# A change to a kernel

A Trainium2 kernel in raw Bass. Each change is traced through the code before it is run; then its result is given, and at the end why.

## The inputs

From the reference program:

~~~python
D_MODEL = 1024
BATCH = 1
SEQ = 256
DEPTH = 2
GRID_W = 64
CTX_LEN = 256
EPS = 1e-6
CONV_DIM = 512
CONV_WIDTH = 31
MLSTM_HEADS = 4
MLSTM_QK = 64
MLSTM_V = 128
MLSTM_CHUNK = 64
AB_SIZES = (CONV_DIM, CONV_DIM, MLSTM_HEADS * MLSTM_QK, MLSTM_HEADS * MLSTM_QK,
            MLSTM_HEADS * MLSTM_V, MLSTM_HEADS * MLSTM_V, 4 * MLSTM_HEADS)
AB_IN = sum(AB_SIZES)
AB_OUT = CONV_DIM + MLSTM_HEADS * MLSTM_V
MLA_HEADS = 16
MLA_Q_LORA = 512
MLA_KV_LORA = 256
MLA_NOPE = 64
MLA_ROPE = 32
MLA_V = 64
MLA_QK = MLA_NOPE + MLA_ROPE
MLA_IN = MLA_Q_LORA + MLA_KV_LORA + MLA_ROPE
ROPE_BASE = 10000.0
ATTN_BLOCK = 128
FFN_DIM = 2816
FFN_CONV_WIDTH = 3
HEAD_DIM = 64
ROPE_THETA = 10000.0
SWA_HEADS = 16
SWA_KV_HEADS = 4
SWA_WINDOW = 128
SWA_BLOCK = 128
SWA_Q = SWA_HEADS * HEAD_DIM
SWA_KV = SWA_KV_HEADS * HEAD_DIM
SWA_IN = SWA_Q + 2 * SWA_KV
NSA_HEADS = 16
NSA_KV_HEADS = 4
CMP_LEN = 32
CMP_STRIDE = 16
CMP_HIDDEN = 256
SEL_BLOCK = 64
SEL_TOPN = 16
NSA_WINDOW = 512
def setup_inputs(seed=0):
    out = dict(first_inputs(seed))
    for name, value in second_inputs(seed + 1).items():
        if name != "x":
            out[name + "_2"] = value
    return out
def setup_inputs(seed=0):
    import zlib
    import numpy as np
    out = dict(_drawn_inputs(seed))
    spreads = {}
    factors = {'ab_conv_b': 6.993,
     'ab_ln_b': 8.0,
     'ab_head_gain': 3.324,
     'mla_q_norm': 7.595,
     'mla_kv_norm': 4.507,
     'mla_q_gain': 8.0,
     'mla_k_gain': 8.0,
     'ffn_conv_b': 6.928,
     'a_sinks_2': 22.32,
     'b_cmp_pos_k_2': 8.0,
     'b_cmp_pos_v_2': 3.825,
     'b_cmp_k_w1_2': 4.328,
     'b_cmp_k_w2_2': 3.83}
    for name, (base, spread) in spreads.items():
        noise = np.random.default_rng([zlib.crc32(name.encode()), seed]).standard_normal(out[name].shape)
        drawn = base * np.exp(spread * noise) if base else spread * noise
        out[name] = jnp.asarray(drawn.astype(out[name].dtype))
    for name, factor in factors.items():
        out[name] = (out[name] * factor).astype(out[name].dtype)
    return out
~~~

## The kernel

This version passes the check below. Parts that the changes do not touch are left out, as marked.

~~~python
import math
import numpy as np
import concourse.bass as bass
from concourse import mybir
from concourse.alu_op_type import AluOpType as ALU
F32 = mybir.dt.float32
F32R = mybir.dt.float32r
BF16 = mybir.dt.bfloat16
U32 = mybir.dt.uint32
ACT = mybir.ActivationFunctionType
AX = mybir.AxisListType
P = 128
D = 1024
KD = D // P
T = 256
TT = T // P
NTOK = 2 * T
# ... lines 18 to 29 left out
NEXP = 8
# ... lines 31 to 38 left out
SLOT = 2048
UNIT = KD * P
DUNIT = 256
UPS = SLOT // UNIT
DPS = SLOT // DUNIT
DQ = D // DUNIT
PLAN = [
    ("ada0", 24), ("ab", 11), ("ada1", 24), ("ab_out", 4),
    ("ffn0_up", FC), ("ffn0_down", FC * DQ // DPS),
    ("mla_in", 3), ("mla_uq", 3), ("mla_ukv", 2), ("mla_out", 4),
    ("ffn1_up", FC), ("ffn1_down", FC * DQ // DPS),
    ("swa_in", 6), ("swa_out", 4),
    ("swiglu_up", F2), ("swiglu_down", F2 * DQ // DPS),
    ("nsa_in", 10), ("nsa_cmp", 4), ("nsa_out", 4),
    ("moe", NEXP * (F2 + F2 * DQ // DPS)),
]
BASE = {}
NSLOT = 0
for _name, _count in PLAN:
    BASE[_name] = NSLOT
# ... lines 59 to 73 left out
for _name, _count in TABLE:
    COL[_name] = (NTAB, _count)
    NTAB += _count
NRES = COL["causal"][0]
ARENA = 21280
def program(nc, stream, table, x_in, out, upto=None):
    ctx_sems = {}
    def sem(name):
        if name not in ctx_sems:
            ctx_sems[name] = nc.alloc_semaphore(name)
        return ctx_sems[name]
# ... lines 85 to 90 stand in the diff
    silu_c = nc.alloc_sbuf_tensor("silu_c", [P, KD, 2], F32)
    ident_b = nc.alloc_sbuf_tensor("ident_b", [P, P], BF16)
    causal_b = nc.alloc_sbuf_tensor("causal_b", [P, P], BF16)
# ... lines 94 to 99 stand in the diff
        if a >= NRES:
            return arena[:, ARENA - NTAB + a:ARENA - NTAB + a + n]
        return tab[:, a:a + n]
    def carve(*sizes):
        at, found = 0, []
        for n in sizes:
            found.append(arena[:, at:at + n])
            at += n
        assert at <= ARENA, at
        return found
    ident = col("ident")
    table_ready, x_ready = sem("table_ready"), sem("x_ready")
    masks_ready, slot_read, out_stored = sem("masks_ready"), sem("slot_read"), sem("out_stored")
# ... lines 113 to 122 left out
    class Slots:
        def __init__(self, pe):
            self.pe, self.n = pe, 0
        def take(self):
            s = self.n % NS
            self.pe.wait_ge(weights_ready[s], 16 * (self.n // NS + 1))
            self.n += 1
            return ring[:, s, :]
    taken = {}
    signals = {}
    class Signals:
        def __init__(self, kind, name, **adds):
            self.kind = kind
            self.base = {k: taken.get((kind, k), 0) for k in adds}
            for k, n in adds.items():
                taken[kind, k] = self.base[k] + n
            signals[name] = self
        def __getitem__(self, key):
            return sem(f"{self.kind}_{key}")
        def wait(self, eng, key, n):
            eng.wait_ge(self[key], self.base[key] + n)
    def slots_read(eng, stage, n):
        eng.wait_ge(slot_read, BASE[stage] + n)
    def units(slot):
        return slot.rearrange("p (u k c) -> p u k c", u=UPS, k=KD)
    PARTS = 12 * UNIT
    parts = nc.alloc_sbuf_tensor("parts", [P, PARTS], F32R)
    class Cut:
        def __init__(self, name, stage, W, nu):
            self.stage, self.nu = stage, nu
            self.buffers = nb = (PARTS - 2 * KD * W) // (2 * UNIT)
            at = KD * W
            self.x_lead = parts[:, 0:at].rearrange("p (k t) -> p k t", k=KD)
            self.x_rest = parts[:, at:2 * at].rearrange("p (k t) -> p k t", k=KD)
            w = parts[:, 2 * at:2 * at + 2 * nb * UNIT].rearrange("p (a b k c) -> p a b k c", a=2, b=nb, k=KD)
            self.w_lead, self.w_rest = w[:, 0], w[:, 1]
            self.G = Signals("cut", name + "_cut", x_lead=KD, x_rest=KD, lead=nu, rest=nu // 2, product=nu)
        def lead(self, act, g):
            if g >= self.nu:
                return
            n = BASE[self.stage] + g // UPS
# ... lines 164 to 169 stand in the diff
            if g >= self.nu:
                return
            n = BASE[self.stage] + g // UPS
            self.G.wait(dve.eng, "lead", g + 1)
            nc.vector.tensor_tensor(self.w_rest[:, g % self.buffers], units(ring[:, n % NS, :])[:, g % UPS],
                                    self.w_lead[:, g % self.buffers].bitcast(F32), ALU.subtract)\
              .then_inc(slot_read if g % UPS == UPS - 1 else self.G["rest"], 1)
        def input_lead(self, act, k, src):
            nc.scalar.activation(self.x_lead[:, k, :], src, ACT.Copy).then_inc(self.G["x_lead"], 1)
        def input_rest(self, dve, k, src):
            self.G.wait(dve.eng, "x_lead", k + 1)
            nc.vector.tensor_tensor(self.x_rest[:, k, :], src, self.x_lead[:, k, :].bitcast(F32), ALU.subtract)\
              .then_inc(self.G["x_rest"], 1)
        def unit(self, pe, g, dst, t0=0):
            if g % UPS == UPS - 1:
                slots_read(pe.eng, self.stage, g // UPS + 1)
            else:
                assert pe.slots.n == BASE[self.stage] + g // UPS
                pe.slots.n += 1
                self.G.wait(pe.eng, "rest", g // UPS + 1)
            wl, wr = self.w_lead[:, g % self.buffers], self.w_rest[:, g % self.buffers]
            for k in range(KD):
                if g == 0:
                    self.G.wait(pe.eng, "x_rest", k + 1)
                xl, xr = self.x_lead[:, k, t0:], self.x_rest[:, k, t0:]
                nc.tensor.matmul(dst, wl[:, k, :], xl, start=(k == 0), stop=False)
# ... lines 196 to 201 stand in the diff
    def start():
        def scalar(act):
            act.eng.wait_ge(table_ready, 16)
            nc.scalar.activation(silu_c[:, :, :], col("c").rearrange("p (k s) -> p k s", k=KD),
                                 ACT.Silu).then_inc(sem("silu_c_ready"), 1)
        def vector(dve):
            dve.eng.wait_ge(table_ready, 16)
            dve.eng.wait_ge(sem("start_masks_in"), 16)
            nc.vector.tensor_copy(ident_b[:, :], ident)
            nc.vector.tensor_copy(causal_b[:, :], col("causal"))
            nc.vector.tensor_copy(band_b[:, :], col("band"))
# ... lines 213 to 220 left out
    def ada_products(pe, layer, first, count):
# ... lines 222 to 225 left out
        for s in range(first, first + count):
# ... lines 227 to 230 left out
            w = pe.slots.take().rearrange("p (k c) -> p k c", k=4)
# ... lines 232 to 234 left out
            mm.then_inc(slot_read, 1)
# ... lines 236 to 246 left out
    def ada_rows_out(eng, copy, layer, first, count):
        for chunk in range(first, first + count):
            slots_read(eng, f"ada{layer}", 2 * (chunk + 1))
# ... lines 250 to 277 left out
    def modulate(name, layer, c0, shift, after):
        W = NTOK - c0
        G = Signals("norm", name, square=KD, meansq=1, std=1, scaled=KD, h=KD * (2 if c0 == 0 else 1))
        segs = [(0, 0), (T, 1)] if c0 == 0 else [(T, 1)]
        sq, std, rstd, tmp = carve(KD * W, W, W, KD * W)
        sq = sq.rearrange("p (k t) -> p k t", k=KD)
        tmp = tmp.rearrange("p (k t) -> p k t", k=KD)
        def scalar(act):
            after(act.eng)
            for k in range(KD):
                nc.scalar.activation(sq[:, k, :], x[:, k, c0:NTOK], ACT.Square)\
                  .then_inc(G["square"], 1)
            G.wait(act.eng, "meansq", 1)
            nc.scalar.activation(std, ps[:, 6, 0:W], ACT.Sqrt, bias=col("eps6")).then_inc(G["std"], 1)
# ... lines 292 to 299 left out
        def tensor(pe):
            for k in range(KD):
                G.wait(pe.eng, "square", k + 1)
                mm = nc.tensor.matmul(ps[:, 6, 0:W], col("over1024"), sq[:, k, :],
                                      start=(k == 0), stop=(k == KD - 1))
            mm.then_inc(G["meansq"], 1)
        def vector(dve):
# ... lines 307 to 310 left out
            for k in range(KD):
                nc.vector.tensor_tensor(tmp[:, k, :], x[:, k, c0:NTOK], rstd, ALU.mult)\
# ... lines 313 to 316 left out
    def mixer0():
        UW = T + 2 * PAD
        (u0, u, qk, v1, sig_o, gi, lfs, cum, rows, mx, neg, zero, gcol, ecol, dg, dec, hs, tmp) = carve(
            4 * 2 * UW, 4 * NTOK, 4 * NTOK, 4 * HEADS_M * (V_M + 1), 4 * NTOK, NTOK, NTOK, NTOK, NTOK,
            NTOK, NTOK, NTOK, 4 * P, 32, 4 * P, 2 * 4 * NTOK // 2 * 1, 4 * NTOK, 4 * NTOK)
# ... lines 322 to 342 left out
        C = Cut(name, "ab", NTOK, 8)
        def tensor(pe):
# ... lines 345 to 350 left out
            w = units(pe.slots.take())
            for k in range(KD):
                mm = nc.tensor.matmul(ps[:, 4, :], w[:, 0, k, :], h[:, k, :], start=(k == 0), stop=(k == KD - 1))
            mm.then_inc(slot_read, 1)
            for s, banks in enumerate([(5, 6), (0, 1)]):
                w = units(pe.slots.take())
# ... lines 357 to 362 left out
                mm.then_inc(slot_read, 1)
            eng.wait_ge(sem("conv_in_ready"), 4)
            eng.wait_ge(sem("m_qk_ready"), 2)
            for s in range(2):
                w = pe.slots.take().rearrange("p (k c) -> p k c", k=4)
# ... lines 368 to 371 left out
                mm.then_inc(slot_read, 1)
# ... lines 373 to 375 left out
            for s, banks in enumerate([(0, 1), (4, 2)]):
                w = units(pe.slots.take())
# ... lines 378 to 381 left out
                mm.then_inc(slot_read, 1)
# ... lines 383 to 387 left out
            for i in range(2 * HEADS_M):
# ... lines 389 to 394 left out
                if d == 0:
                    if i:
                        eng.wait_ge(sem("m_weights_ready"), i)
                    for j in range(4):
                        t0 = 0 if j < 2 else T
                        mm = nc.tensor.matmul(ps[:, j, t0:NTOK], qk[half, 2 + hd // 2, j * P:(j + 1) * P],
                                              qk[half, hd // 2, t0:NTOK], start=True, stop=True)
# ... lines 402 to 432 left out
        def scalar(act):
            eng = act.eng
            C.lead(act, 0)
# ... lines 436 to 438 left out
            C.lead(act, 1)
            for b in range(4):
                for c in range(2):
                    C.lead(act, 2 * b + C.buffers + c)
                C.done(eng, 2 * b + 2)
                nc.scalar.activation(sg[:, b, :], ps[:, 2 * (b % 2) + 1, :], ACT.Sigmoid)\
                  .then_inc(sem("conv_gate_ready"), 1)
            slots_read(eng, "ab", 5)
# ... lines 447 to 453 left out
            for n, bank in enumerate((5, 6, 0, 1)):
                slots_read(eng, "ab", 6 + n // 2)
                nc.scalar.activation(qk[:, n, :], ps[:, bank, :], ACT.Copy,
                                     scale=(1.0 if n < 2 else QK_M ** -0.5)).then_inc(sem("m_qk_ready"), 1)
            slots_read(eng, "ab", 9)
            for t, bank in enumerate((2, 3, 5, 6)):
                nc.scalar.activation(v1[:, t, :, 0:V_M], ps[:, bank, :].rearrange("p (h v) -> p h v", h=HEADS_M),
                                     ACT.Copy).then_inc(sem("m_v_ready"), 1)
            for n, bank in enumerate((0, 1, 4, 2)):
                slots_read(eng, "ab", 10 + n // 2)
                nc.scalar.activation(sig_o[:, n, :], ps[:, bank, :], ACT.Sigmoid).then_inc(sem("m_sig_o_ready"), 1)
            eng.wait_ge(sem("m_cols_done"), 1)
            nc.scalar.activation(gcol[:, :, :], ps[:, 3, :].rearrange("p (t r) -> p t r", t=4), ACT.Copy)\
# ... lines 467 to 471 left out
            for i in range(2 * HEADS_M):
# ... lines 473 to 485 left out
                ada_rows_out(eng, lambda o, v: nc.scalar.activation(o, v, ACT.Copy), 1,
# ... lines 487 to 505 left out
        def vector(dve):
            eng = dve.eng
            eng.wait_ge(sem("m_borders_ready"), 1)
            C.rest(dve, 0)
            for k in range(KD):
                C.input_rest(dve, k, h[:, k, :])
            C.rest(dve, 1)
            for b in range(4):
                for c in range(2):
                    C.rest(dve, 2 * b + C.buffers + c)
# ... lines 516 to 523 left out
            dve.add(nc.vector.tensor_tensor(mx, mx, lfs, ALU.subtract))
# ... lines 525 to 529 left out
            ctx_r, lat_r = slice(T - 1, None, -1), slice(NTOK - 1, T - 1, -1)
# ... lines 531 to 537 left out
            for r in (f, g):
                dve.add(nc.vector.tensor_tensor(rows[r, :], gi[r, :], cum[r, :], ALU.subtract))
# ... lines 540 to 548 left out
            nc.vector.scalar_tensor_tensor(rows[32:36, :], cum[f, :], -1.0, mx[f, :], ALU.mult, ALU.subtract)
            nc.vector.scalar_tensor_tensor(rows[96:100, :], cum[g, :], -1.0, mx[g, :], ALU.mult, ALU.subtract)\
              .then_inc(sem("m_rows_ready"), 1)
            cw = col("conv_w").rearrange("p (b t) -> p b t", b=4)
            last = [0] * 4
            def taps(a, b_):
                for t in range(a, min(b_, TAPS)):
                    for b in range(4):
                        o = u[:, b, :].rearrange("p (s t) -> p s t", s=2)
                        i = u0[:, b, :, t:t + T]
                        if t == 0:
                            last[b] = dve.add(nc.vector.tensor_scalar(o, i, cw[:, b, 0:1], col("conv_b")[:, b:b + 1],
                                                                      ALU.mult, ALU.add))
                        else:
                            dve.settle(last[b])
                            last[b] = dve.add(nc.vector.scalar_tensor_tensor(o, i, cw[:, b, t:t + 1], o,
# ... lines 565 to 567 left out
            for i in range(2 * HEADS_M):
# ... lines 569 to 597 left out
                dst = hs if d == 0 else tmp4
                nc.vector.tensor_tensor(dst[:, :, hd, :], o[:, :, 0:V_M], sc2.to_broadcast([P, 4, V_M]), ALU.mult)\
# ... lines 600 to 613 left out
            for b in range(4):
                nc.vector.tensor_tensor(u[:, b, :], u[:, b, :], ps[:, 7, :], ALU.subtract)\
# ... lines 616 to 633 left out
    def out_proj(name, plan, c0, ready, layer=None, gate=None, src=None):
        G = Signals("residual", name, x=KD)
        W = NTOK - c0
        src = h if src is None else src
        C = Cut(name, plan, W, KD)
        def tensor(pe):
            for m in range(KD):
                C.unit(pe, m, ps[:, m, 0:W])
        def scalar(act):
            for g in range(2):
                C.lead(act, g)
            ready(act.eng)
            for k in range(KD):
                C.input_lead(act, k, src[:, k, c0:NTOK])
            for g in range(2, KD):
                C.lead(act, g)
        def vector(dve):
            for g in range(2):
                C.rest(dve, g)
            for k in range(KD):
                C.input_rest(dve, k, src[:, k, c0:NTOK])
            for g in range(2, C.buffers):
                C.rest(dve, g)
            for m in range(KD):
                C.rest(dve, m + C.buffers)
                C.done(dve.eng, m + 1)
                residual(m, ps[:, m, 0:W], c0, layer, gate, G["x"])
        return dict(name=name, tensor=tensor, scalar=scalar, vector=vector)
    def residual(m, y, c0, layer, gate, signal):
        if gate is None:
            nc.vector.scalar_tensor_tensor(x[:, m, c0:NTOK], x[:, m, c0:NTOK], ALPHA, y, ALU.mult, ALU.add)\
              .then_inc(signal, 1)
            return
        segs = [(0, 0), (T, 1)] if c0 == 0 else [(T, 1)]
        for t0, s in segs:
            ins = nc.vector.scalar_tensor_tensor(x[:, m, t0:t0 + T], y[:, t0 - c0:t0 - c0 + T],
                                                 mods[:, layer, gate * 8 + m, s:s + 1], x[:, m, t0:t0 + T],
                                                 ALU.mult, ALU.add)
        ins.then_inc(signal, 1)
# ... lines 673 to 685 stand in the diff
            for f in range(nblk):
                if f >= 2:
# ... lines 688 to 707 stand in the diff
                src_ready(act, k)
# ... lines 709 to 714 stand in the diff
                if conv:
                    G.wait(act.eng, "conv", f + 1)
                    nc.scalar.activation(t2[:, f % 2, :], t1[:, f % 2, :], ACT.Gelu_apprx_tanh)\
                      .then_inc(G["act"], 1)
                else:
                    C.done(act.eng, 2 * f + 2)
                    if f >= 2:
# ... lines 722 to 738 stand in the diff
                                                    ALU.mult, ALU.add))
                    dve.settle()
                    dve.add(nc.vector.scalar_tensor_tensor(t[:, :, 1:T], g[:, :, 0:T - 1], cw[:, layer, f, 0:1],
                                                           t[:, :, 1:T], ALU.mult, ALU.add))
                    dve.settle()
                    nc.vector.scalar_tensor_tensor(t[:, :, 0:T - 1], g[:, :, 1:T], cw[:, layer, f, 2:3],
# ... lines 745 to 754 stand in the diff
    def attention(name, n_it, scores, segments, factors, values, exp_scale, before):
        nseg = max(len(segments(i)) for i in range(n_it))
        G = Signals("attention", name, scores=n_it, max=n_it, exp=n_it, probs=n_it, turn=n_it, turned=n_it,
                    out=n_it, pair=n_it // (2 * TT))
        PW = 528
        base = ATT_BASE
        p = arena[:, base:base + 2 * PW].rearrange("p (b c) -> p b c", b=2)
        pt = arena[:, base + 2 * PW:base + 2 * PW + 2 * 640].rearrange("p (b j t) -> p b j t", b=2, j=5)
        st = arena[:, base + 2 * PW + 1280:base + 2 * PW + 1280 + 64].rearrange("p (b c) -> p b c", b=2)
        def tensor(pe):
            before(pe.eng)
            for step in range(n_it + 2):
# ... lines 767 to 771 left out
                if 1 <= step <= n_it:
# ... lines 773 to 776 left out
                    for j, (c, n, _) in enumerate(values(it)):
                        dst = ps[0:n, 4 + it % 2, j * P:(j + 1) * P] if j < 4 else ps[0:n, 2 + it % 2, P:2 * P]
                        mm = nc.tensor.transpose(dst, p[:, it % 2, c:c + n], ident)
# ... lines 780 to 792 left out
        def scalar(act):
            for step in range(n_it + 2):
# ... lines 795 to 810 left out
                if step >= 2:
                    it = step - 2
                    head, i = it // TT, it % TT
                    if head % 2 == 1 and i == TT - 1:
                        G.wait(act.eng, "out", it + 1)
                        nc.scalar.activation(h[:, head // 2, T:NTOK], ps[:, 6 + (head // 2) % 2, 0:T], ACT.Copy)\
                          .then_inc(G["pair"], 1)
        def vector(dve):
            for step in range(n_it + 2):
# ... lines 820 to 849 left out
                if step < n_it:
# ... lines 851 to 855 left out
                    while n < len(segs):
# ... lines 857 to 873 left out
    KT0, QT0, V0 = 0, H_MLA * NTOK, H_MLA * NTOK + H_MLA * T
    ATT_BASE = V0 + 4 * H_MLA * V_MLA
    def mla_proj():
# ... lines 877 to 888 left out
        assert at <= ARENA
# ... lines 890 to 895 left out
        q_raw = h.rearrange("p k t -> p (k t)")[:, 2 * NTOK:2 * NTOK + 2 * w96].rearrange("p (t c) -> p t c", t=2)
        tiles = [("q", 0), ("q", 1)] + [("k", t) for t in range(4)]
        S = lambda s: sem(f"mla_{s}")
        def tensor(pe):
            eng = pe.eng
            for s in range(2):
                w = units(pe.slots.take())
                for u in range(UPS):
                    for k in range(KD):
                        if s == 0 and u == 0:
                            h_block_ready(pe, "mla_mod", 0, k)
                        mm = nc.tensor.matmul(ps[:, 2 * s + u, 0:T], w[:, u, k, :], h[:, k, T:NTOK],
                                              start=(k == 0), stop=(k == KD - 1))
                mm.then_inc(slot_read, 1)
            w = units(pe.slots.take())
            for u in range(UPS):
# ... lines 912 to 914 left out
            mm.then_inc(slot_read, 1)
# ... lines 916 to 932 left out
            for n in range(3):
                w = pe.slots.take().rearrange("p (k c) -> p k c", k=4)
# ... lines 935 to 938 left out
                mm.then_inc(slot_read, 1)
            w0 = pe.slots.take().rearrange("p (n k c) -> p n k c", n=2, k=2)
            w1 = pe.slots.take().rearrange("p (n k c) -> p n k c", n=2, k=2)
            for n in range(len(tiles)):
                if n + 1 < len(tiles) and tiles[n + 1][0] == "k":
# ... lines 944 to 949 left out
                    for c in range(4):
# ... lines 951 to 956 left out
                        else:
                            mm.then_inc(slot_read, 1)
# ... lines 959 to 966 left out
        def scalar(act):
            eng = act.eng
            for b in range(2):
                slots_read(eng, "mla_in", 3)
# ... lines 971 to 974 left out
            nc.scalar.activation(kr[:, :, :], ps[:, 6, 0:4 * ROPE].rearrange("p (t c) -> p t c", t=4), ACT.Copy)\
# ... lines 976 to 980 left out
            for n in range(3):
                slots_read(eng, "mla_uq", n + 1)
                for t in range(2):
                    nc.scalar.activation(q_raw[:, t, n * 512:(n + 1) * 512], ps[:, 2 * n + t, :], ACT.Copy)\
                      .then_inc(S("q_raw"), 1)
            def fill(n):
# ... lines 987 to 990 left out
                if kind == "q":
                    eng.wait_ge(S("q_raw"), 6)
                    nc.scalar.activation(tile.rearrange("p h c -> p (h c)"), q_raw[:, t, :], ACT.Copy)\
                      .then_inc(S("tile"), 1)
                else:
# ... lines 996 to 1000 left out
                    nc.scalar.activation(tile[:, :, NOPE:QK_MLA], kr[:, t:t + 1, :].to_broadcast([P, H_MLA, ROPE]),
                                         ACT.Copy).then_inc(S("tile"), 1)
# ... lines 1003 to 1026 left out
        def turned_out(eng, unit, n, c):
            kind, t = tiles[n]
            dst = (qT if kind == "q" else kT)[:, 4 * c:4 * c + 4, t * P:(t + 1) * P]
            src = ps[0:QK_MLA, 4 + c, :].rearrange("p (h t) -> p h t", h=4)
            eng.wait_ge(S("turn"), 4 * n + c + 1)
            if unit is nc.scalar:
                if 4 * n + c:
                    eng.wait_ge(S("turned"), 4 * n + c)
                nc.scalar.activation(dst, src, ACT.Copy).then_inc(S("turned"), 1)
            else:
                eng.wait_ge(S("turned"), 4 * n + c)
                nc.vector.tensor_copy(dst, src).then_inc(S("turned"), 1)
# ... lines 1039 to 1108 left out
        G = Signals("ln", name, mean=1, square=KD, var=1, centred=KD, std=1, scaled=KD, x=KD)
# ... lines 1110 to 1146 left out
    def swa():
        name = "swa_in"
        q, k, v, qr, kr, t1 = carve(KD * T, 2 * T, TT * T, KD * T, KV2 * T, 4 * T)
# ... lines 1150 to 1154 left out
        t1 = t1.rearrange("p (n t) -> p n t", n=4)
        S = lambda s: sem(f"swa_{s}")
# ... lines 1157 to 1159 left out
        C = Cut(name, "swa_in", T, 10)
        def tensor(pe):
# ... lines 1162 to 1171 left out
            mm.then_inc(slot_read, 1)
            rotate_tensor(pe, name, jobs, lambda n: pe.eng.wait_ge(S("copied"), 10), (4, 5, 6, 7))
        def scalar(act):
# ... lines 1175 to 1180 left out
            for b in range(10):
                C.lead(act, b + C.buffers)
                C.done(act.eng, b + 1)
                dst = q[:, b, :] if b < 8 else k[:, b - 8, :]
                nc.scalar.activation(dst, ps[:, b % 8, 0:T], ACT.Copy).then_inc(S("copied"), 1)
            slots_read(act.eng, "swa_in", 6)
            for t in range(TT):
                nc.scalar.activation(v[:, t, :], ps[:, 2 + t, 0:T], ACT.Copy).then_inc(S("v"), 1)
# ... lines 1189 to 1195 left out
        def scores(it):
            head, i = it // TT, it % TT
            half = slice(64 * (head % 2), 64 * (head % 2) + 64)
            W = (i + 1) * P
# ... lines 1200 to 1215 left out
        for n, (src, plain, rot, dst) in enumerate(jobs):
# ... lines 1217 to 1227 left out
        for n, (src, plain, rot, dst) in enumerate(jobs):
# ... lines 1229 to 1245 left out
    def nsa():
        name = "nsa_in"
        q, kk_, v, gates, ksr, kwr, t1, cmpk, cmpv, blk, hidc, vcc, kcc = carve(
# ... lines 1249 to 1256 left out
        t1 = t1.rearrange("p (n t) -> p n t", n=4)
# ... lines 1258 to 1263 left out
        S = lambda s: sem(f"nsa_{s}")
        C = Cut(name, "nsa_in", T, 16)
# ... lines 1266 to 1278 left out
        def tensor(pe):
# ... lines 1280 to 1285 left out
            for s in range(2):
# ... lines 1287 to 1291 left out
                mm.then_inc(slot_read, 1)
# ... lines 1293 to 1300 left out
            for n in range(2):
# ... lines 1302 to 1304 left out
                for m in range(2):
# ... lines 1306 to 1309 left out
                    mm.then_inc(slot_read, 1)
            w2k = col("w2k").rearrange("p (m c) -> p m c", m=2)
            w2v = col("w2v").rearrange("p (m c) -> p m c", m=2)
            eng.wait_ge(S("hid"), 1)
# ... lines 1314 to 1317 left out
            eng.wait_ge(S("hid"), 2)
# ... lines 1319 to 1324 left out
        def scalar(act):
# ... lines 1326 to 1332 left out
            for b in range(16):
                C.lead(act, b + C.buffers)
                C.done(eng, b + 1)
                dst = q[:, b, :] if b < 8 else kvs[:, (b - 8) // 2, b % 2, :]
                nc.scalar.activation(dst, ps[:, b % 8, 0:T], ACT.Copy).then_inc(S("copied"), 1)
# ... lines 1338 to 1344 left out
            for n in range(2):
                slots_read(eng, "nsa_cmp", 2 * (n + 1))
                nc.scalar.activation(hidc[:, n, :, :], ps[:, n, 0:P].rearrange("p (m c) -> p m c", m=2)[:, :, 0:NB],
                                     ACT.Gelu_apprx_tanh).then_inc(S("hid"), 1)
            eng.wait_ge(S("kcc_done"), 1)
            nc.scalar.activation(kcc, ps[:, 3, 0:NB], ACT.Copy).then_inc(S("kcc"), 1)
            eng.wait_ge(S("vcc_done"), 1)
            nc.scalar.activation(vcc[0:NCMP, :, :], ps[0:NCMP, 2, 0:KV2 * HD].rearrange("p (g c) -> p g c", g=KV2),
                                 ACT.Copy).then_inc(S("vcc"), 1)
# ... lines 1354 to 1373 left out
        def scores(it):
# ... lines 1375 to 1377 left out
            W = (i + 1) * P
# ... lines 1379 to 1386 left out
        def segments(it):
            W = (it % TT + 1) * P
# ... lines 1389 to 1394 left out
        def values(it):
            head, i = it // TT, it % TT
            g = head // G2
            W = (i + 1) * P
# ... lines 1399 to 1407 left out
    def moe():
        NR = NEXP + EXTRA
        NU, ND = F2, F2 * D // SLOT
# ... lines 1411 to 1414 left out
        x_tok, hid, t1, hT, S_, Sg, GT, y, lg, mx8, ix8, pick, gate, RK, GV, sel, part, sm = carve(
# ... lines 1416 to 1418 left out
        CUTS, NC = 4, 2 * NU
# ... lines 1420 to 1422 left out
        hid = hid.rearrange("p (f s) -> p f s", f=F2)
        t1 = t1.rearrange("p (b c) -> p b c", b=2)
        hT = hT.rearrange("p (b c) -> p b c", b=2)
        S_ = S_.rearrange("p (t s) -> p t s", t=TT)
# ... lines 1427 to 1432 left out
        RK = RK.rearrange("p (t r) -> p t r", t=TT)
        GV = GV.rearrange("p (t r) -> p t r", t=TT)
# ... lines 1435 to 1438 left out
        S = lambda s: sem(f"moe_{s}")
# ... lines 1440 to 1443 left out
        def extra_slots(sync):
            sp = sync.eng
            n = round_count(sp)
            with sp.If(n > NEXP):
                with sp.Fori(NEXP, n) as r:
                    e = sp.value_load(rounds_u[0:1, bass.ds(r - (NEXP - 1), 1)], min_val=0, max_val=NEXP - 1)
                    for i in range(NSL):
                        s = (first + i) % NS
                        sp.wait_ge(slot_read, r * NSL + (first + i + 1 - NS))
# ... lines 1453 to 1461 left out
        def tensor(pe):
# ... lines 1463 to 1477 left out
            R = ps[:, 7, 64:64 + 3 * NEXP].rearrange("p (n e) -> p n e", n=3)
# ... lines 1479 to 1502 left out
            with eng.Fori(0, n) as r:
# ... lines 1504 to 1506 left out
                def hidden_turn(g):
                    eng.wait_ge(S("hidden"), r * NG + (g + 1))
                    if g:
                        eng.wait_ge(S("hid"), r * NG + g)
# ... lines 1511 to 1516 left out
                for g in range(NG):
                    if g >= 2:
                        eng.wait_ge(S("hidden"), r * NG + (g - 1))
                    for i in range(8 * g, 8 * g + 8):
                        if i % 2:
                            eng.wait_ge(slot_read, r * NSL + (first + i // 2 + 1))
                        else:
                            eng.wait_ge(S("rest"), r * NU + (i // 2 + 1))
                        dst = ps[:, 2 * (g % 2) + i // 4 % 2, :]
                        for m in range(2):
                            k = 2 * (i % 4) + m
                            wl, wr = w_cut[:, 0, i % CUTS, m, :], w_cut[:, 1, i % CUTS, m, :]
# ... lines 1529 to 1531 left out
                        mm.then_inc(S("product"), 1)
# ... lines 1533 to 1542 left out
                for f in range(F2):
# ... lines 1544 to 1547 left out
                    if f % GRP == 0:
                        eng.wait_ge(S("hid"), r * NG + (f // GRP + 1))
# ... lines 1550 to 1554 left out
                    if f % 2 == 1:
                        mm.then_inc(slot_read, 1)
            spread(n)
        def scalar(act):
# ... lines 1559 to 1562 left out
            for t in range(TT):
                eng.wait_ge(S("x_turn"), t + 1)
                nc.scalar.activation(x_tok[:, t, :, :], ps[:, 2 + 2 * t:4 + 2 * t, :].rearrange("p a (k c) -> p (a k) c", c=P),
                                     ACT.Copy).then_inc(S("x_tok"), 1)
            eng.wait_ge(S("diff"), 1)
            nc.scalar.activation(sm[:, 2:4], sm[:, 0:2], ACT.Exp).then_inc(S("exp"), 1)
            def tokens_lead(m, r):
                eng.wait_ge(S("gathered"), r + 1)
                nc.scalar.activation(x_lead[:, 4 * m:4 * m + 4, :], ps[:, 2 + m, :].rearrange("p (k s) -> p k s", k=4),
                                     ACT.Copy).then_inc(S("x_lead"), 1)
            def outputs(r):
                eng.wait_ge(S("zeroed"), 1)
                eng.wait_ge(slot_read, r * NSL + first)
                nc.scalar.activation(y[:, 0:512], ps[:, 4, :], ACT.Copy).then_inc(S("y_act"), 1)
# ... lines 1577 to 1579 left out
            with eng.Fori(0, n) as r:
                def lead(i):
                    if i >= NC:
                        return
                    q = first + i // 2
                    eng.wait_ge(weights_ready[q % NS], r * (16 * NSL // NS) + 16 * (q // NS + 1))
                    if i >= CUTS:
                        eng.wait_ge(S("product"), r * NC + (i - CUTS + 1))
                    nc.scalar.activation(w_cut[:, 0, i % CUTS], ring[:, q % NS, (i % 2) * UNIT:(i % 2 + 1) * UNIT]
                                         .rearrange("p (k c) -> p k c", k=2), ACT.Copy).then_inc(S("lead"), 1)
                def hidden_out(g):
                    eng.wait_ge(S("turn"), r * NG + (g + 1))
                    nc.scalar.activation(hid[:, GRP * g:GRP * g + GRP, :],
                                         ps[:, 7, :].rearrange("p (j s) -> p j s", j=GRP), ACT.Copy)\
                      .then_inc(S("hid"), 1)
# ... lines 1595 to 1597 left out
                for g in range(NG):
                    for j in range(8):
                        lead(8 * g + CUTS + j)
                    eng.wait_ge(S("product"), r * NC + 8 * (g + 1))
                    if g >= 2:
                        eng.wait_ge(S("hidden"), r * NG + (g - 1))
                    nc.scalar.activation(t1[:, g % 2, :], ps[:, 2 * (g % 2), :], ACT.Silu).then_inc(S("silu"), 1)
                    if g >= 1:
                        hidden_out(g - 1)
                    if g == 3:
                        eng.wait_ge(S("sg_turn"), r + 1)
                        nc.scalar.activation(GT[:, :], ps[:, 6, 0:T], ACT.Copy).then_inc(S("GT"), 1)
# ... lines 1610 to 1617 left out
        def vector(dve):
# ... lines 1619 to 1626 left out
            nc.vector.tensor_tensor(sm[:, 0:2], mx8[:, :, 1], mx8[:, :, 0], ALU.subtract).then_inc(S("diff"), 1)
# ... lines 1628 to 1656 left out
            R = ps[:, 7, 64:64 + 3 * NEXP].rearrange("p (n e) -> p n e", n=3)
# ... lines 1658 to 1692 left out
            def outputs(r):
                eng.wait_ge(S("zeroed"), 1)
                eng.wait_ge(slot_read, r * NSL + first)
# ... lines 1696 to 1706 left out
            with eng.Fori(0, n) as r:
                def rest(i):
                    if i >= NC:
                        return
                    eng.wait_ge(S("lead"), r * NC + (i + 1))
                    nc.vector.tensor_tensor(w_cut[:, 1, i % CUTS],
                                            ring[:, (first + i // 2) % NS, (i % 2) * UNIT:(i % 2 + 1) * UNIT]
                                            .rearrange("p (k c) -> p k c", k=2),
                                            w_cut[:, 0, i % CUTS].bitcast(F32), ALU.subtract)\
                      .then_inc(slot_read if i % 2 else S("rest"), 1)
                rest(0)
                eng.wait_ge(slot_read, r * NSL + first)
# ... lines 1719 to 1725 left out
                for g in range(NG):
# ... lines 1727 to 1731 left out
                    nc.vector.tensor_tensor(hT[:, g % 2, :], t1[:, g % 2, :], ps[:, 2 * (g % 2) + 1, :], ALU.mult)\
                      .then_inc(S("hidden"), 1)
# ... lines 1734 to 1741 left out
            for k in range(KD):
                nc.vector.tensor_copy(x[:, k, T:NTOK], x[:, k, 0:T]).then_inc(S("x"), 1)
# ... lines 1744 to 1747 left out
    def done(name, key):
        return lambda eng, n=None: signals[name].wait(eng, key, KD if n is None else n)
# ... lines 1750 to 1767 left out
    add(ffn("swiglu", F2, T, False, None, None, lambda act, k: signals["ln1"].wait(act.eng, "x", k + 1), x))
# ... lines 1769 to 1790 left out
    with nc.Block() as block:
        @block.sync
        def _(sp):
            sp.dma_start(tab[:, :], table[:, 0:NRES]).then_inc(table_ready, 16)
            sp.dma_start(arena[:, ARENA - NTAB + NRES:ARENA], table[:, NRES:NTAB]).then_inc(sem("start_masks_in"), 16)
# ... lines 1796 to 1799 left out
            with sp.Fori(1, used // NS) as r:
                for s in range(NS):
                    sp.wait_ge(slot_read, r * NS + (s + 1 - NS))
                    sp.dma_start(ring[:, s, :], stream[bass.ds(r * NS + s, 1), :, :].rearrange("o p c -> (o p) c"))\
                      .then_inc(weights_ready[s], 16)
            for n in range(used // NS * NS, used):
                sp.wait_ge(slot_read, n + 1 - NS)
# ... lines 1807 to 1809 left out
            sp.dma_start(out, x[:, :, T:NTOK] if upto is None else x[:, :, :]).then_inc(out_stored, 16)
# ... lines 1811 to 1853 left out
    parts = {
        "ada0": [rows_of(i["ada_w"][0][:, 512 * c:512 * (c + 1)], 4) for c in range(ADA_CHUNKS)],
        "ada1": [rows_of(i["ada_w"][1][:, 512 * c:512 * (c + 1)], 4) for c in range(ADA_CHUNKS)],
        "ab": [pairs(a, g), np.concatenate([blocks(gp), np.zeros((1, P, UNIT), ab.dtype)]), blocks(q), blocks(k),
               rows_of(v, 4), blocks(o)],
        "ab_out": [blocks(i["ab_w_out"][0])],
# ... lines 1860 to 1982 left out
~~~

## The check

Each version is built for the chip and then run in the instruction-level simulator with its race detector on. The run must end, and the outputs must be finite and agree with the reference within bounds. A version can fail by a data race, a semaphore race, a deadlock, NaN or inf, wrong values, a read of memory that it has not written, or a refusal by the build. The simulator fills memory that was never written with NaN and refuses most reads of bytes that still belong to an earlier tile. The race detector takes semaphore waits and drains, with what follows from them, as order. Queue order serves between TensorE's matmuls and transposes, except in the row-tile case below; on another engine it does not order a compute instruction's write after an earlier compute instruction's read, whatever the distance. It also counts as data races, when nothing orders them, two engines on one PSUM bank and 32-partition quadrant, reads included; two matmuls from different row tiles of one tiling mode into one bank and quadrant; and two Pool instructions in which different Q7 cores both read or both write the same 16 partitions, the cores being counted from each operand's start partition. A wait on an engine's compute instruction covers its earlier compute instructions. Most reads of SBUF or PSUM bytes last written under another tensor's name are refused, padding included.

## Change 1, to the kernel above

~~~diff
--- before.py
+++ after.py
@@ -85,6 +85,7 @@
     ring = nc.alloc_sbuf_tensor("ring", [P, NS, SLOT], F32)
     x = nc.alloc_sbuf_tensor("x", [P, KD, NTOK], F32)
     h = nc.alloc_sbuf_tensor("h", [P, KD, NTOK], F32)
+    h_r = nc.alloc_sbuf_tensor_at("h_r", [P, KD, NTOK], F32R, offset=nc.sbuf_base - 4 * KD * NTOK)
     tab = nc.alloc_sbuf_tensor("tab", [P, NRES], F32)
     mods = nc.alloc_sbuf_tensor("mods", [P, 2, 48, 2], F32)
     ada_rows = nc.alloc_sbuf_tensor("ada_rows", [34, 512], F32)
@@ -94,6 +95,7 @@
     band_b = nc.alloc_sbuf_tensor("band_b", [P, P], BF16)
     cmpm_b = nc.alloc_sbuf_tensor("cmpm_b", [P, TT * 16], BF16)
     arena = nc.alloc_sbuf_tensor("arena", [P, ARENA], F32)
+    arena_r = nc.alloc_sbuf_tensor_at("arena_r", [P, ARENA], F32R, offset=nc.sbuf_base - 4 * ARENA)
     ps = nc.alloc_psum_tensor("ps", [P, 8, 512], F32)
     def col(name):
         a, n = COL[name]
@@ -164,6 +166,8 @@
             act.eng.wait_ge(weights_ready[n % NS], 16 * (n // NS + 1))
             if g >= self.buffers:
                 self.G.wait(act.eng, "product", g - self.buffers + 1)
+            elif g == 0 and self.G.base["product"]:
+                self.G.wait(act.eng, "product", 0)
             nc.scalar.activation(self.w_lead[:, g % self.buffers], units(ring[:, n % NS, :])[:, g % UPS], ACT.Copy)\
               .then_inc(self.G["lead"], 1)
         def rest(self, dve, g):
@@ -196,6 +200,14 @@
                 nc.tensor.matmul(dst, wl[:, k, :], xr, start=False, stop=False)
                 mm = nc.tensor.matmul(dst, wr[:, k, :], xl, start=False, stop=(k == KD - 1))
             mm.then_inc(self.G["product"], 1)
+        def halves(self, pe, g):
+            if g % UPS == UPS - 1:
+                slots_read(pe.eng, self.stage, g // UPS + 1)
+            else:
+                assert pe.slots.n == BASE[self.stage] + g // UPS
+                pe.slots.n += 1
+                self.G.wait(pe.eng, "rest", g // UPS + 1)
+            return self.w_lead[:, g % self.buffers], self.w_rest[:, g % self.buffers]
         def done(self, eng, g):
             self.G.wait(eng, "product", g)
     stages = []
@@ -673,13 +685,19 @@
     def ffn(name, nblk, c0, conv, layer, gate, src_ready, src):
         W = NTOK - c0
         nseg = W // T
-        G = Signals("ffn", name, hidden=nblk, conv=nblk if conv else 0, act=nblk)
+        NU, ND = 2 * nblk, nblk * DQ * DUNIT // UNIT
+        PER = UNIT // DUNIT
+        G = Signals("ffn", name, hidden=nblk, conv=nblk if conv else 0, act=nblk, hid_lead=nblk, hid_rest=nblk)
         R = Signals("residual", name, x=KD)
-        C = Cut(name, f"{name}_up", W, 2 * nblk)
-        hid, t1, t2 = carve(nblk * W, 2 * W, 2 * W)
-        hid = hid.rearrange("p (f t) -> p f t", f=nblk)
+        C = Cut(name, f"{name}_up", W, NU + ND)
+        assert BASE[f"{name}_down"] == BASE[f"{name}_up"] + NU // UPS
+        t1, t2 = carve(2 * W, 2 * W)
         t1 = t1.rearrange("p (b t) -> p b t", b=2)
         t2 = t2.rearrange("p (b t) -> p b t", b=2)
+        room = [arena_r[:, 4 * W + n * W:4 * W + (n + 1) * W] for n in range((ARENA - 4 * W) // W)]
+        room += [h_r.rearrange("p k t -> p (k t)")[:, n * W:(n + 1) * W] for n in range(KD * NTOK // W)]
+        hid_lead, hid_rest = room[0:nblk], room[nblk:2 * nblk]
+        assert len(hid_rest) == nblk
         cw = col("ffn_cw").rearrange("p (l f w) -> p l f w", l=2, w=3)
         cb = col("ffn_cb").rearrange("p (l f) -> p l f", l=2)
         def tensor(pe):
@@ -688,20 +706,21 @@
                     G.wait(pe.eng, "hidden", f - 1)
                 for c in range(2):
                     C.unit(pe, 2 * f + c, ps[:, 2 * (f % 2) + c, 0:W])
-            G.wait(pe.eng, "hidden", nblk)
-            w = None
-            for q in range(DQ):
-                if q >= 2:
-                    R.wait(pe.eng, "x", 2 * (q - 1))
-                for f in range(nblk):
-                    n = q * nblk + f
-                    if n % DPS == 0:
-                        w = pe.slots.take().rearrange("p (n m c) -> p n m c", n=DPS, m=2)
+            for g in range(ND):
+                wl, wr = C.halves(pe, NU + g)
+                for j in range(PER):
+                    q, f = (g * PER + j) // nblk, (g * PER + j) % nblk
+                    if q == 0:
+                        G.wait(pe.eng, "hid_rest", f + 1)
+                    elif q >= 2 and f == 0:
+                        R.wait(pe.eng, "x", 2 * (q - 1))
                     for m in range(2):
-                        mm = nc.tensor.matmul(ps[:, 4 + 2 * (q % 2) + m, 0:W], w[:, n % DPS, m, :], hid[:, f, :],
-                                              start=(f == 0), stop=(f == nblk - 1))
-                    if n % DPS == DPS - 1:
-                        mm.then_inc(slot_read, 1)
+                        dst = ps[:, 4 + 2 * (q % 2) + m, 0:W]
+                        a, b = wl[:, 2 * j + m, :], wr[:, 2 * j + m, :]
+                        nc.tensor.matmul(dst, a, hid_lead[f], start=(f == 0), stop=False)
+                        nc.tensor.matmul(dst, a, hid_rest[f], start=False, stop=False)
+                        mm = nc.tensor.matmul(dst, b, hid_lead[f], start=False, stop=(f == nblk - 1))
+                mm.then_inc(C.G["product"], 1)
         def scalar(act):
             C.lead(act, 0)
             for k in range(KD):
@@ -709,6 +728,9 @@
                 C.input_lead(act, k, src[:, k, c0:NTOK])
             for g in range(1, C.buffers):
                 C.lead(act, g)
+            def hidden_lead(f):
+                G.wait(act.eng, "hidden", f + 1)
+                nc.scalar.activation(hid_lead[f], t1[:, f % 2, :], ACT.Copy).then_inc(G["hid_lead"], 1)
             for f in range(nblk):
                 for c in range(2):
                     C.lead(act, 2 * f + C.buffers + c)
@@ -722,17 +744,26 @@
                         G.wait(act.eng, "hidden", f - 1)
                     nc.scalar.activation(t2[:, f % 2, :], ps[:, 2 * (f % 2), 0:W], ACT.Silu)\
                       .then_inc(G["act"], 1)
+                hidden_lead(f)
+            for g in range(NU + C.buffers, NU + ND):
+                C.lead(act, g)
         def vector(dve):
             C.rest(dve, 0)
             for k in range(KD):
                 C.input_rest(dve, k, src[:, k, c0:NTOK])
             for g in range(1, C.buffers):
                 C.rest(dve, g)
+            def hidden_rest(f):
+                G.wait(dve.eng, "hid_lead", f + 1)
+                nc.vector.tensor_tensor(hid_rest[f], t1[:, f % 2, :], hid_lead[f].bitcast(F32), ALU.subtract)\
+                  .then_inc(G["hid_rest"], 1)
             for f in range(nblk):
                 for c in range(2):
                     C.rest(dve, 2 * f + C.buffers + c)
                 C.done(dve.eng, 2 * f + 2)
                 if conv:
+                    if f >= 2:
+                        G.wait(dve.eng, "hid_rest", f - 1)
                     g = ps[:, 2 * (f % 2), 0:W].rearrange("p (s t) -> p s t", s=nseg)
                     t = t1[:, f % 2, :].rearrange("p (s t) -> p s t", s=nseg)
                     dve.add(nc.vector.tensor_scalar(t, g, cw[:, layer, f, 1:2], cb[:, layer, f:f + 1],
@@ -745,10 +776,20 @@
                                                    t[:, :, 0:T - 1], ALU.mult, ALU.add)\
                       .then_inc(G["conv"], 1)
                 G.wait(dve.eng, "act", f + 1)
-                nc.vector.tensor_tensor(hid[:, f, :], t2[:, f % 2, :], ps[:, 2 * (f % 2) + 1, 0:W], ALU.mult)\
+                if not conv and f >= 2:
+                    G.wait(dve.eng, "hid_rest", f - 1)
+                nc.vector.tensor_tensor(t1[:, f % 2, :], t2[:, f % 2, :], ps[:, 2 * (f % 2) + 1, 0:W], ALU.mult)\
                   .then_inc(G["hidden"], 1)
+                if f:
+                    hidden_rest(f - 1)
+            hidden_rest(nblk - 1)
+            g = NU + C.buffers
             for q in range(DQ):
-                slots_read(dve.eng, f"{name}_down", -(-(q + 1) * nblk // DPS))
+                last = NU + -(-(q + 1) * nblk // PER)
+                while g < min(last + C.buffers, NU + ND):
+                    C.rest(dve, g)
+                    g += 1
+                C.done(dve.eng, last)
                 for m in range(2):
                     residual(2 * q + m, ps[:, 4 + 2 * (q % 2) + m, 0:W], c0, layer, gate, R["x"])
         return dict(name=name, tensor=tensor, scalar=scalar, vector=vector)
~~~

### Trace

1. The diff in order.
- `h_r` and `arena_r`: F32R tensors placed at `nc.sbuf_base` minus the size of the tensor allocated on the line above.
- `Cut.lead`: a wait on `product` at the stage's base when g == 0.
- `Cut.halves`: the waits of `unit`, returning two weight halves.
- `ffn` setup: new `hid_lead`/`hid_rest` signals, a Cut of NU + ND units, `t1`/`t2` at the arena's start, and `room` blocks in `arena_r` and then `h_r`.
- `ffn` tensor: down products as three matmuls into banks 4 to 7.
- `ffn` scalar: `hidden_lead`, and leads for the down units.
- `ffn` vector: `hidden_rest`, waits before `t1` is rewritten, and down rests with `C.done` in place of `slots_read`.

2. Do the aliases lie on their partners? `h` takes 4*8*512 = 16384 bytes and `arena` 4*21280 = 85120 = 2660*32. Both are whole multiples of 32, so subtracting the size gives the start if the base sits at the end of the last tensor. Each alias directly follows its partner. Whether `alloc_sbuf_tensor_at` leaves the base alone is not printed. `parts` is allocated later from whatever base results.

3. `lead`: can the new wait hang or miss? For ffn0 the base is the total of the earlier Cuts, so ACT waits for all earlier products before overwriting `w_lead[0]`. Those products need only leads that ACT issued earlier. Later leads and `input_lead` follow the wait on ACT. DVE rests follow `lead`, and x rests follow `x_lead`, so the parts area is safe between stages. Only PE increments this semaphore.

4. Sizes, for nblk = FC = 22 (2816/128).
- NU = 44, PER = 1024/256 = 4, ND = 22*4*256/1024 = 22.
- Up takes 22 slots and down 22*4/8 = 11; 66 units at UPS = 2 make 33 slots. The assert on BASE holds because the plan lists up and down next to each other.
- `rest` is declared 66//2 = 33, matching the even units.
- The old slot view was (n 8, m 2, c 128). The unit view has u 2, k 8, and k = 2j+m with piece 4g+j names the same bytes.

5. Room at W = 512: (21280-2048)//512 = 37 arena blocks plus 8 in `h_r` make 45, and 44 are needed. Lead blocks are 0..21; rest blocks are 22..43, so `hid_rest` for f = 15..21 lies in `h_r`. `room` starts at 4W, after `t1` and `t2`. At W = 256, 79 arena blocks suffice for 44. F2 is not printed, so swiglu's numbers cannot be formed.

6. Who last wrote those bytes under the name read? `hid_lead[f]` is written by ACT and `hid_rest[f]` by DVE, both through the R names. PE and the bitcast read use the same names. `t1` stays under `arena`. Closed inside `ffn`.

7. Is `h` still needed when `h_r` is written? ACT's `input_lead` reads precede `hid_lead` on ACT, and DVE waits for that. DVE's own `input_rest` reads need more than queue order: PE waits `x_rest`, increments `product`, and DVE waits `C.done(2f+2)` before any `hidden_rest`. That closes the write after read.

8. Later users of `h` and `arena`. The last `C.done` is 44 + 22 = 66, so every PE read of room blocks ends before the last residual. The next norm waits through `after` on ACT; its DVE lines are left out, though DVE itself passed that `C.done`. The norm declares 2*KD increments of `h` for c0 == 0, so all of `h` can be rewritten. Mask columns in the arena tail: `mixer0` carves 21280 exactly, so the tail was already given up. Whether some later stage reads arena padding it does not write depends on lines left out.

9. `t1` reuse. DVE writes conv output into `t1[f%2]`, ACT runs Gelu into `t2`, then DVE overwrites `t1[f%2]` after `act` f+1, so Gelu's read is done. At f = 2 the conv waits `hid_rest` 1, which `hidden_rest(0)` gave in iteration 1. That DVE read followed `hid_lead` 1, so ACT's read is done too. At f = 21 the wait is for 20, given by `hidden_rest(19)` in iteration 20. The non-conv path has the same wait before its multiply. `hidden_rest` reads DVE's own `t1` write only after ACT's `hid_lead`, which waited `hidden`. `t2`: ACT has waited `hidden` f-1 before rewriting it.

10. Deadlock with two buffers (12288-8192 over 2048 = 2). f = 0: leads 2 and 3 wait products 1 and 2, which PE gives from units 0 and 1. Conv, Gelu, multiply and `hidden_lead(0)` follow. f = 21: leads 44 and 45 wait products 43 and 44; rests 44 and 45 follow. Unit 44 needs `hid_rest` 1..4, long given. DVE gives `hid_rest` 22 before rest 46, so nothing circles.

11. The down phase.
- q = 0: last = 44+6 = 50. Rests 46..51; lead 51 needs product 50. Unit 49 holds pieces 20..23, which end q = 0 and begin q = 1 in banks 6 and 7.
- q = 1: last 55, rests to 56. Unit 55 starts with piece 44 (q = 2), waiting x 2, given after q = 0.
- q = 2: last 61, rests to 62. Unit 60 holds piece 66 (q = 3), waiting x 4, given after q = 1.
- q = 3: last 66, rests 63..65.
With four buffers the rests reach 53, 58, 64 and 65, needing products at most 50, 55 and 61. No circle there either.

12. PSUM. Does a residual read meet a PE write? During q = 1 PE writes banks 6 and 7 while DVE reads 4 and 5; q = 2 waits for x. Two groups never share a bank, and `start` falls on f == 0 only. The PSUM page's rule on one `first_mm` group per bank holds.

13. Slot accounting. The removed `take` waited on `weights_ready`; now `lead` does, and rest follows it. The removed PE increment of `slot_read` is made by DVE at odd units. PE waits for BASE+33 at the last unit, so the next stage's PE increments come after DVE's. `pe.slots.n` advances 33 times, once per even unit.

14. Legality. ACT copies to F32R in SBUF. DVE subtracts two SBUF inputs, all from partition 0, so the quadrant warning of the Trainium skill's VectorE page does not apply. PE takes both operands in F32R, W at most 512, one bank per output as the PSUM page requires. The lead/rest form adds precision to the down product.

15. Weighing. No fault was found. The riskiest new access is `hid_rest` in `h_r` over the stage's own source, closed by `C.done(dve.eng, 2 * f + 2)` through PE's `x_rest` wait. What remains is the allocator's treatment of the aliases and an unseen later read of arena bytes left under `arena_r`. The forecast is a pass.

Verdict before the run: it passes the check (chance of passing: 79 in 100).

### Result

The version passed the check. It also gave the right result on a Trainium2 chip.

## Why change 1 passed

A near version failed with a data race:

~~~text
RaceCondition: Single-core race (core 0)
WRITE(parts) without proper synchronization with prior op READ(parts) which is DVE instruction #1010, but this WRITE is only synchronized with DVE instructions through #1007.
Prior Instruction I-16229 : DVE TensorTensor wait:S[cut_lead]>=155 out=[dt.float32r@parts_set+8192:[[12288, 128], [1, 1024]]] in=[dt.float32@ring_set+4096:[[6144, 128], [1, 1024]], dt.float32@parts_set+4096:[[12288, 128], [1, 1024]]] op=AluOpType.subtract  update:S[cut_rest]++1
[cut]
~~~

From that version to this one:

~~~diff
--- before.py
+++ after.py
@@ -167,4 +167,6 @@
             if g >= self.buffers:
                 self.G.wait(act.eng, "product", g - self.buffers + 1)
+            elif g == 0 and self.G.base["product"]:
+                self.G.wait(act.eng, "product", 0)
             nc.scalar.activation(self.w_lead[:, g % self.buffers], units(ring[:, n % NS, :])[:, g % UPS], ACT.Copy)\
               .then_inc(self.G["lead"], 1)
~~~

The weakest place is the hand-over of `parts` between Cut stages. The deciding rule comes from the check: a write must be ordered after an earlier read on another engine by waits.

In the near version the message's read is `rest`: it reads `w_lead` at 4096, so W = 256 with four buffers. `cut_lead` 155 fits ffn1's unit 64 if the Cuts before it hold 8 + 8 + 66 + 8 = 90 units. Its slot, 108 + 32 = 140, is 2 modulo 3, matching ring offset 4096.

The writer is not named. It is likely `swa_in`'s ACT `lead(0)`, which also writes `parts` at 4096. ACT's last wait on that buffer chain was lead 65's, for product 62. That covers PE through unit 61 and DVE through rest 61. Rests 61 to 64 are adjacent in DVE's loop, which matches 1007 to 1010.

The added wait is for `product` at the stage's base. PE's last unit passes `slots_read`, so rest 65, and with it rest 64, is complete first.

In the starting kernel the down slots carried no Cut units. PE raised `slot_read` for them after all up products, so the next stage's `weights_ready` wait covered every rest.

The trace in hindsight. The forecast was right. Step 3 decided it, by naming the product wait before `w_lead[0]`, but it never named the DVE read that the wait protects, and step 15 ranked `hid_rest` as riskier.

Step 3 is false in "need only leads that ACT issued earlier": `unit` also waits `rest` or `slot_read`, and `x_rest`.

Step 12 is false in "Two groups never share a bank": q = 0 and q = 2 share banks 4 and 5, q = 1 and q = 3 share 6 and 7, kept apart in time by `R.wait`.

Step 11 omitted that, with four buffers, rest 65 needs product 62.

Step 14 is false in "adds precision to the down product": the removed matmul took `w` and `hid` in F32, and the new form replaces it by three F32R products that leave out rest times rest.

Steps 2 and 8 rested on unseen lines, and step 4 inferred FC = 22. The pass settles the alias placement and later arena reads for this kernel.

To carry over. When more units pass through a shared staging buffer at a stage's end, check that the next stage's first write there waits for the last reader on every engine, not only for its own input.
